# A change to a kernel

A Trainium2 kernel in Tile. Each change is traced through the code before it is run; then its result is given, and at the end why.

## The inputs

From the reference program:

~~~python
D_MODEL = 1024
BATCH = 1
SEQ = 512
DEPTH = 1
GRID_W = 64
NA_HEADS = 8
NA_HEAD_DIM = 64
NA_WIN_H_MAX = 8
NA_WIN_W = 16
NA_WIDTH = NA_HEADS * NA_HEAD_DIM
MLA_HEADS = 8
MLA_Q_RANK = 384
MLA_KV_RANK = 256
MLA_NOPE_DIM = 64
MLA_ROPE_DIM = 32
MLA_V_DIM = 64
MLA_WIDTH = MLA_HEADS * MLA_V_DIM
ROPE_BASE = 10000.0
Q_BLOCK = 128
MIX_WIDTH = NA_WIDTH + MLA_WIDTH
IN_PROJ_WIDTH = 3 * NA_WIDTH + MLA_Q_RANK + MLA_KV_RANK + MLA_ROPE_DIM
PEER_HEADS = 8
PEER_N_KEYS = 128
PEER_N_EXPERTS = PEER_N_KEYS * PEER_N_KEYS
PEER_KEY_DIM = 256
PEER_TOPK = 16
PEER_CHUNK = 128
PLE_DIM = 256
DN_ALPHA = float((2 * DEPTH) ** 0.25)
DN_BETA = float((8 * DEPTH) ** -0.25)
LN_EPS = 1e-5
kernel_name = "hybrid_na_mla_peer_deepnorm_block"
_drawn_inputs = setup_inputs
def setup_inputs(seed: int = 0) -> dict:
    key = jax.random.key(seed)
    ks = jax.random.split(key, 24)
    f32 = jnp.float32
    nrm = lambda k, shape, sc: jax.random.normal(k, shape, f32) * sc
    D = D_MODEL
    qd = MLA_NOPE_DIM + MLA_ROPE_DIM
    return {
        "x": nrm(ks[0], (BATCH, SEQ, D), 1.0),
        "p": nrm(ks[1], (DEPTH, BATCH, SEQ, PLE_DIM), 1.0),
        "emb_ln_g": 1.0 + nrm(ks[2], (D,), 0.02),
        "emb_ln_b": nrm(ks[3], (D,), 0.02),
        "w_in": nrm(ks[4], (DEPTH, D, IN_PROJ_WIDTH), D ** -0.5),
        "mla_q_norm_g": 1.0 + nrm(ks[5], (DEPTH, MLA_Q_RANK), 0.02),
        "mla_kv_norm_g": 1.0 + nrm(ks[6], (DEPTH, MLA_KV_RANK), 0.02),
        "w_uq": nrm(ks[7], (DEPTH, MLA_Q_RANK, MLA_HEADS * qd), MLA_Q_RANK ** -0.5),
        "w_ukv": nrm(ks[8], (DEPTH, MLA_KV_RANK, MLA_HEADS * (MLA_NOPE_DIM + MLA_V_DIM)), MLA_KV_RANK ** -0.5),
        "na_rpb": nrm(ks[9], (DEPTH, NA_HEADS, 2 * NA_WIN_H_MAX - 1, 2 * NA_WIN_W - 1), 0.5),
        "w_o": nrm(ks[10], (DEPTH, MIX_WIDTH, D), MIX_WIDTH ** -0.5 * DN_BETA),
        "ln1_g": 1.0 + nrm(ks[11], (DEPTH, D), 0.02),
        "ln1_b": nrm(ks[12], (DEPTH, D), 0.02),
        "peer_w_q": nrm(ks[13], (DEPTH, D, PEER_HEADS * PEER_KEY_DIM), D ** -0.5),
        "peer_sub_keys": nrm(ks[14], (DEPTH, 2, PEER_N_KEYS, PEER_KEY_DIM // 2), (PEER_KEY_DIM // 2) ** -0.5),
        "peer_u": nrm(ks[15], (DEPTH, PEER_N_EXPERTS, D), D ** -0.5),
        "peer_v": nrm(ks[16], (DEPTH, PEER_N_EXPERTS, D), DN_BETA * PEER_HEADS ** -0.5),
        "ple_w": nrm(ks[17], (DEPTH, PLE_DIM, D), PLE_DIM ** -0.5 * DN_BETA),
        "ple_gate_w": nrm(ks[18], (DEPTH, D, D), D ** -0.5),
        "ple_gate_b": nrm(ks[19], (DEPTH, D), 0.02),
        "ln2_g": 1.0 + nrm(ks[20], (DEPTH, D), 0.02),
        "ln2_b": nrm(ks[21], (DEPTH, D), 0.02),
    }
def setup_inputs(seed=0):
    import zlib
    import numpy as np
    out = dict(_drawn_inputs(seed))
    spreads = {}
    factors = {'mla_q_norm_g': 8.0,
     'mla_kv_norm_g': 8.0,
     'ple_gate_b': 28.182,
     'ln2_g': 8.746,
     'ln2_b': 8.128,
     'na_rpb': 4.672}
    for name, (base, spread) in spreads.items():
        noise = np.random.default_rng([zlib.crc32(name.encode()), seed]).standard_normal(out[name].shape)
        drawn = base * np.exp(spread * noise) if base else spread * noise
        out[name] = __import__('jax').numpy.asarray(drawn.astype(out[name].dtype))
    for name, factor in factors.items():
        out[name] = (out[name] * factor).astype(out[name].dtype)
    return out
~~~

## The kernel

This version passes the check below. Parts that the changes do not touch are left out, as marked.

~~~python
import math
from contextlib import ExitStack
import concourse.bass as bass
import concourse.tile as tile
from concourse import mybir
from concourse._compat import with_exitstack
from concourse.masks import make_identity
F32 = mybir.dt.float32
F32R = mybir.dt.float32r
I32 = mybir.dt.int32
F16 = mybir.dt.float16
U32 = mybir.dt.uint32
AF = mybir.ActivationFunctionType
OP = mybir.AluOpType
AX = mybir.AxisListType
PSUM = bass.MemoryType.PSUM
D = 1024
T = 512
GRID_W = 64
ROWS = 8
HEADS = 8
NK = 128
TOPK = 16
ALPHA = float(2.0 ** 0.25)
EPS = 1e-5
QD = 96
N_G = 128
N_D = T - N_G
N_S = 128
N_U = N_D - N_S
GT = 32
GB = 8
LEAD = 104
# ... lines 34 to 40 stand in the diff
BESIDE = 26
PRE = BESIDE
OWN = 1.2
OWN_G = 0.7
OWN_G_LATE = 4.0
SEAM = 7.0
WAIT = 8.4
OWN_LATE = 10.0
LATE = 0.57
OT = 8
OV = 5
W_SCALE = 32768.0
G_SPLIT = 1.0
OI_ACT = 2
SPLIT_OH, SPLIT_OJ = 1.0, 0.65
NEG = -1e30
NA_KEYS = 256
NA_FROM = (0, 64, 192, 256)
GATS = 8
NO_GATHER = 1
GE_AHEAD = 3
# ... lines 62 to 67 stand in the diff
GAP_SMALL, GAP_EDGE, GAP_SUMS, GAP_ROUTE = 96, 216, 128, 40
ROW_N = [TOPK // (a + 1) for a in range(TOPK)]
ROW_ST = [sum(ROW_N[:a]) for a in range(TOPK)]
N_CAND = sum(ROW_N)
@with_exitstack
def tile_encoder_layer(ctx: ExitStack, tc: tile.TileContext, A: dict, out: bass.AP):
    nc = tc.nc
    fixed = ctx.enter_context(tc.tile_pool(name="fixed", bufs=1))
    small = ctx.enter_context(tc.tile_pool(name="small", bufs=4))
    small.tile([128, GAP_SMALL], F32, name="gap", bufs=1)
    keep = ctx.enter_context(tc.tile_pool(name="keep", bufs=1))
    psH = ctx.enter_context(tc.tile_pool(name="psH", bufs=2, space=PSUM))
    wst = ctx.enter_context(tc.tile_pool(name="wst", bufs=2))
    dram = ctx.enter_context(tc.tile_pool(name="dram", bufs=1, space=bass.MemoryType.DRAM))
    edge = ctx.enter_context(tc.tile_pool(name="edge", bufs=1, side="right"))
    edge.tile([128, GAP_EDGE], F32, name="edge")
    ones = edge.tile([128, 128], F32, name="ones")
    nc.gpsimd.memset(ones, 1.0)
    ple_dram = dram.tile([4, 128, D], F32, name="ple_dram")
    ident = fixed.tile([128, 128], F32, name="ident")
    make_identity(nc, ident)
    def r32(ap):
        return ap.bitcast(F32)
    turned = []
    def split(hi, lo, src, scale=None):
        if scale is None:
            cut = nc.scalar.copy(hi, src), nc.vector.tensor_tensor(lo, src, r32(hi), op=OP.subtract)
            for ins, prev in zip(cut, turned):
                tc.add_manual_dep(ins.ins, prev.ins.name, mybir.DependencyInfo(mybir.DependencyClass.NoSync,
                                                                               mybir.DependencyReason.DATA),
                                  reason="order")
            return cut
        else:
            nc.scalar.mul(hi, src, scale)
            nc.vector.scalar_tensor_tensor(lo, src, scale, r32(hi), op0=OP.mult, op1=OP.subtract)
    def stream(src, shape, scale=None):
        raw = wst.tile([128] + shape, F32, name="raw", bufs=3)
        nc.sync.dma_start(raw, src)
        hi = wst.tile([128] + shape, F32R, name="whi")
        lo = wst.tile([128] + shape, F32R, name="wlo")
        cut = split(hi, lo, raw, scale)
        return (hi, lo, cut[0]) if cut else (hi, lo)
    def mm3(ps, a, b, start, stop):
        nc.tensor.matmul(ps, a[0], b[0], start=start, stop=False)
        nc.tensor.matmul(ps, a[0], b[1], start=False, stop=False)
        nc.tensor.matmul(ps, a[1], b[0], start=False, stop=stop)
    def rsqrt_refine(y, y0, v, t):
        nc.vector.tensor_tensor(t, v, y0, op=OP.mult)
        nc.vector.tensor_tensor(t, t, y0, op=OP.mult)
        nc.vector.tensor_scalar(t, t, -0.5, 1.5, op0=OP.mult, op1=OP.add)
        nc.vector.tensor_tensor(y, t, y0, op=OP.mult)
    def layer_norm(r, g, b, sums=None, scr=None):
        ys = small.tile([128, 8], F32, name="ln_y")
        ve, sd, y0, y, t, ss = (ys[:, i:i + 1] for i in range(6))
        mu = small.tile([128, 2], F32, name="ln_mu")
        if sums is None:
            st = small.tile([128, 2, 6], F32, name="ln_st")
            for i in range(2):
                nc.vector.bn_stats(st[:, i, :], r[:, i * 512:(i + 1) * 512])
            nc.vector.bn_aggr(mu, st)
            nc.vector.tensor_scalar(ve, mu[:, 1:2], EPS, None, op0=OP.add)
            neg = None
        else:
            neg = mu[:, 1:2]
            nc.vector.tensor_tensor(neg, sums[:, 0:1], sums[:, 1:2], op=OP.add)
            nc.vector.tensor_scalar(neg, neg, -1.0 / D, None, op0=OP.mult)
            sq = wst.tile([128, D], F32, name="raw", bufs=3) if scr is None else scr
            nc.scalar.activation(sq, r, AF.Square, bias=neg, accum_out=ss)
            nc.vector.tensor_scalar(ve, ss, 1.0 / D, EPS, op0=OP.mult, op1=OP.add)
        nc.scalar.sqrt(sd, ve)
        nc.vector.reciprocal(y0, sd)
        rsqrt_refine(y, y0, ve, t)
        if neg is None:
            nc.vector.scalar_tensor_tensor(r, r, mu[:, 0:1], g, op0=OP.subtract, op1=OP.mult)
        else:
            nc.vector.scalar_tensor_tensor(r, r, neg, g, op0=OP.add, op1=OP.mult)
        nc.vector.scalar_tensor_tensor(r, r, y, b, op0=OP.mult, op1=OP.add)
    def row_bcast(pool, src, name, bufs=1):
        t = pool.tile([128, D], F32, name=name, bufs=bufs)
        nc.sync.dma_start(t, bass.AP(tensor=src.tensor, offset=src.offset, ap=[[0, 128], [1, D]]))
# ... lines 148 to 152 left out
    at = pA.enter_context(tc.tile_pool(name="at", bufs=1))
    ps6 = pA.enter_context(tc.tile_pool(name="ps6", bufs=2, space=PSUM))
    def ps_tile(name, bufs=2):
# ... lines 156 to 194 left out
    def run_heads(kinds, feeds, at_unit):
# ... lines 196 to 198 left out
        def step():
            while feeds:
                if next(feeds[0][1], feeds) is not feeds:
                    return True
                feeds.pop(0)
            return False
        for i in range(-2, len(ids) + 1):
            if i + 2 < len(ids):
                u = ids[i + 2]
                while feeds and feeds[0][0] <= 4 * u[0] + u[1] and step():
                    pass
                probs[u] = kinds[u[0]][0](*u[1:])
            fed += kinds[ids[max(0, min(i, len(ids) - 1))][0]][3]
            while fed >= 1:
                step()
                fed -= 1
            if 0 <= i < len(ids):
                kd, m, b, hh = ids[i]
                if kd:
                    pts[ids[i]] = transposed([probs.pop(ids[i])], kinds[kd][2])
                elif hh:
                    pts[kd, m, b] = transposed([probs.pop((kd, m, b, x)) for x in range(2)], kinds[kd][2])
            if i >= 2 and i % 2 == 0:
                kd, m, b, _ = ids[i - 1]
                if kd:
                    kinds[kd][1](m, b, [pts.pop((kd, m, b, hh)) for hh in range(2)])
                elif b % 2:
                    kinds[kd][1](m, b, [pts.pop((kd, m, x)) for x in (b - 1, b)])
            if i in at_unit:
                at_unit[i]()
        while step():
            pass
# ... lines 231 to 236 left out
    with tc.tile_pool(name="ln0", bufs=1, reuse_waits="tile") as ln0, \
# ... lines 238 to 240 left out
        def value_weight(kk):
            raw = wst.tile([128, 2, 512], F32, name="raw", bufs=3) if kk < 3 else ln0.tile([128, 2, 512], F32,
                                                                                         name="vraw3")
            nc.sync.dma_start(raw, A["w_in"][kk * 256:(kk + 1) * 256, 1024:1536].rearrange("(k p) n -> p k n", p=128))
            vraw.append(raw)
# ... lines 246 to 268 left out
            ps = ps_tile("mm")
# ... lines 270 to 293 left out
        def norm_end(c):
            mu, ys = stats.pop(c)
# ... lines 296 to 299 left out
        def turn(c):
            out = []
            for g in range(2):
# ... lines 303 to 307 left out
                out.append((hTh[at_g], hTl[at_g], ps.rearrange("p (a b) -> p a b", b=128)))
# ... lines 309 to 393 left out
    def proj_T(ps, w, m=128):
        for _ in proj_steps(ps, w, m):
            pass
# ... lines 397 to 405 left out
    srcs.append(part_src(A["w_uv"], 0, 512, 2))
    for m in range(4):
        if m % 2 == 0:
            srcs.append(part_src(A["w_qr"], m // 2 * 256, 256, 3))
        srcs += [part_src(A["w_qn"], m * 128, 128, 3), part_src(A["w_uk"], m * 128, 128, 2)]
    ready = []
    def next_weight():
        w = ready.pop() if ready else stream(*srcs.pop(0))
        if srcs:
            ready.append(stream(*srcs.pop(0)))
        return w
    def latent_k(i, lat):
# ... lines 418 to 425 left out
        lat.append((cg, sq))
# ... lines 427 to 509 left out
        ps = ps_tile("mm")
# ... lines 511 to 518 left out
    def na_product(m, b, pts):
# ... lines 520 to 529 left out
        if b == 3:
            split(aTh[:, m, :], aTl[:, m, :], na_pv.pop(m))
# ... lines 532 to 562 left out
        px, py = ps_tile("pj"), ps_tile("pj")
# ... lines 564 to 567 left out
        nc.vector.tensor_tensor(py, py, sinT, op=OP.mult)
        nc.vector.tensor_tensor(t1, t1, py, op=OP.add)
# ... lines 570 to 598 left out
    def mla_scores(m, c, par):
        nonlocal n_sc
# ... lines 601 to 613 left out
    def mla_product(m, c, pts):
# ... lines 615 to 621 left out
        if c == 3:
            split(aTh[:, 4 + m, :], aTl[:, 4 + m, :], mla_pv.pop(m))
    def load_w2():
        for kk in range(4):
            raw = wst.tile([128, 2, 512], F32, name="raw", bufs=3)
            nc.sync.dma_start(raw, A["w_o"][kk * 256:(kk + 1) * 256, 512:1024].rearrange("(k p) n -> p k n", p=128))
            split(late_tiles["w2h"][:, 2 * kk:2 * kk + 2], late_tiles["w2l"][:, 2 * kk:2 * kk + 2], raw)
# ... lines 629 to 639 left out
    with tc.manual_schedule(engines={nc.tensor.engine}):
        lat_k = []
        for part in (latent_k(0, lat_k), latent_k(1, lat_k), na_proj(0)):
            for _ in part:
                pass
        norm = latent_k_norm(lat_k)
        next(norm)
        for _ in rope_key():
            pass
        next(norm)
# ... lines 650 to 655 left out
    ops = [ps_tile("mm"), ps_tile("mm"), ps_tile("pj"), ps_tile("pj")]
# ... lines 657 to 668 left out
    praw = wst.tile([128, 2, T], F32, name="raw", bufs=3)
# ... lines 670 to 683 left out
        ps = ps_tile("mm")
        for k in range(2):
            mm3(ps, (pTh[:, k, cs], pTl[:, k, cs]), (ple_w[0][:, k], ple_w[1][:, k]), k == 0, k == 1)
        pl = aw.tile([128, 512], F32, name="p_exp", bufs=4)
        nc.scalar.copy(pl, ps)
        nc.sync.dma_start(ple_dram[c, :, 512:1024], pl)
    p3.close()
    pA.close()
    NGC, NDC = N_G // 128, N_D // 128
    NTG = N_D // GT
    ts = slice(T - N_U, T)
    u_rows, v_rows = A["u_rows"], A["v_rows"]
    ge_dram = dram.tile([SPILL, 128, N_U], F32, name="ge_dram")
    g_dram = dram.tile([NTG, 128, 128 * GT], F32, name="g_dram")
    pB = ctx.enter_context(tc.tile_pool(name="pB", bufs=1, reuse_waits="tile"))
    base = [pB.tile([128, D], F32, name=f"base_{c}") if c < NGC else h[c] for c in range(4)]
    g_sel = pB.tile([128, NGC, 128], F32, name="g_sel")
    i_sel = pB.tile([128, NGC, 128], I32, name="i_sel")
    hdot = pB.tile([128, NGC, 128], F32, name="hdot")
    pB.tile([128, GAP_SUMS], F32, name="gap")
    ge_t = {}
    def expert_in(i):
        ps = psH.tile([128, 512], F32, name="hp")
        u = stream(A["uT"][i], [8, 128])
        turned[:] = u[2:]
        for k in range(8):
            mm3(ps[:, :N_U], (u[0][:, k], u[1][:, k]), (hTh[:, k, ts], hTl[:, k, ts]), k == 0, k == 7)
        ge = pB.tile([128, N_U], F32, name="ge", bufs=GES)
        nc.scalar.activation(ge, ps[:, :N_U], AF.Gelu)
        if i < SPILL:
            nc.sync.dma_start(ge_dram[i], ge)
        else:
            ge_t[i] = ge
    pX = ctx.enter_context(tc.tile_pool(name="pX", bufs=1, reuse_waits="tile"))
    pK = ctx.enter_context(tc.tile_pool(name="pK", bufs=1, reuse_waits="tile"))
    pW = ctx.enter_context(tc.tile_pool(name="pW", bufs=1, reuse_waits="tile"))
    whole = pW.tile([128, 8, N_U], F32, name="whole")
    pR = ExitStack()
    rt = pR.enter_context(tc.tile_pool(name="rt", bufs=1, reuse_waits="tile"))
    ps6 = pR.enter_context(tc.tile_pool(name="ps6b", bufs=2, space=PSUM, reuse_waits="tile"))
    v_all = rt.tile([128, 4, 8, 2, 16], F32, name="v_all")
    i_all = rt.tile([128, 4, 8, 2, 16], U32, name="i_all")
    rt.tile([128, GAP_ROUTE], F32, name="gap")
    iota_i = rt.tile([128, 128], I32, name="e1")
    nc.gpsimd.iota(iota_i, pattern=[[1, 128]], base=0, channel_multiplier=0)
    iota = edge.tile([128, 128], F32, name="iota")
    nc.vector.tensor_copy(iota, iota_i)
    start_c = rt.tile([128, 16, 8], F16, name="start_c")
    dst_c = rt.tile([128, 16, 8], F16, name="dst_c")
    count_c = rt.tile([128, 16, 8], F16, name="count_c")
    for a in range(16):
        nc.gpsimd.memset(start_c[:, a], float(ROW_ST[a]))
        nc.gpsimd.memset(dst_c[:, a], float(ROW_ST[a] - (ROW_ST[a - 1] if a else 0)))
        nc.gpsimd.memset(count_c[:, a], float(a))
    def top16(vals, idx, src, tmp):
        nc.vector.max(vals[:, 0:8], src)
        nc.vector.max_index(idx[:, 0:8], vals[:, 0:8], src)
        nc.vector.match_replace(tmp, vals[:, 0:8], src, LOW)
        nc.vector.max(vals[:, 8:16], tmp)
        nc.vector.max_index(idx[:, 8:16], vals[:, 8:16], tmp)
    rw = pR.enter_context(tc.tile_pool(name="rw", bufs=1, reuse_waits="tile"))
    h_s = rw.tile([128, D], F32, name="h_s")
    gb = rw.tile([128, D], F32, name="gb")
    for k in range(8):
        nc.gpsimd.tensor_tensor(whole[:, k, :], r32(hTh[:, k, ts]), r32(hTl[:, k, ts]), op=OP.add)
    pQ = ExitStack()
    rq = pQ.enter_context(tc.tile_pool(name="rq", bufs=1, reuse_waits="tile"))
    skT = rq.tile([128, 2, 128], F32, name="skT")
    rq.tile([128, 128], F32, name="tk_t", bufs=2)
    nc.sync.dma_start(skT, A["skT"])
    def sub_scores(g, ps):
        qT = rq.tile([128, 512], F32, name="q_t", bufs=2)
        nc.scalar.copy(qT, ps)
        pt = ps_tile("tr")
        for c in range(4):
            nc.tensor.matmul(pt[:, c * 128:(c + 1) * 128], qT[:, c * 128:(c + 1) * 128], skT[:, g % 2, :],
                             start=True, stop=True)
        s = rq.tile([128, 4, 128], F32, name="sc", bufs=3)
        nc.scalar.copy(s, pt.rearrange("p (c k) -> p c k", c=4))
        for c in range(4):
            tmp = rq.tile([128, 128], F32, name="tk_t", bufs=2)
            top16(v_all[:, c, g // 2, g % 2], i_all[:, c, g // 2, g % 2], s[:, c, :], tmp)
    pb = ExitStack()
# ... lines 767 to 783 stand in the diff
    for g in range(16):
        if g == 6:
            tc.keep_in_program_order(nc.sync.dma_start(gb, bass.AP(
                tensor=A["gate_b"].tensor, offset=A["gate_b"].offset, ap=[[0, 128], [1, D]])))
            nc.sync.dma_start(h_s, h[NGC])
        if g == 1:
            turned.extend(end_of_norm)
        w = stream(A["w_q"][:, g * 128:(g + 1) * 128].rearrange("(k p) n -> p k n", p=128), [8, 128])
        turned.clear()
        if g:
            i, t = next(homes)
            early[i] = t
            tc.keep_in_program_order(nc.sync.dma_start(t, A["uT"][i]))
        ps = ps_tile("mm", 4)
        if g < 2:
            first.append((w, ps))
            if g == 0:
                continue
            for lo in (0, 256):
                for w, ps in first:
                    for k in range(8):
                        mm3(ps[:, lo:lo + 256], (w[0][:, k], w[1][:, k]),
                            (hTh[:, k, lo:lo + 256], hTl[:, k, lo:lo + 256]), k == 0, k == 7)
            for j, (w, ps) in enumerate(first):
                sub_scores(j, ps)
            continue
        for k in range(8):
            mm3(ps, (w[0][:, k], w[1][:, k]), (hTh[:, k, :], hTl[:, k, :]), k == 0, k == 7)
        sub_scores(g, ps)
    pQ.close()
    rg = pR.enter_context(tc.tile_pool(name="rg", bufs=1, reuse_waits="tile"))
    rs = pR.enter_context(tc.tile_pool(name="rs", bufs=1, reuse_waits="tile"))
    def route(c, res):
        v = v_all[:, c]
        cand = rt.tile([128, 8, N_CAND], F32, name="cand")
        def v1(a, na, n):
            return v[:, :, 0, a:a + na].unsqueeze(3).to_broadcast([128, 8, na, n])
        def v2(na, n):
            return v[:, :, 1, 0:n].unsqueeze(2).to_broadcast([128, 8, na, n])
        a = 0
        while a < 16:
            na = sum(1 for x in ROW_N if x == ROW_N[a])
            n = ROW_N[a]
            o = cand[:, :, ROW_ST[a]:ROW_ST[a] + na * n].rearrange("p h (a n) -> p h a n", n=n)
            nc.vector.tensor_tensor(o, v1(a, na, n), v2(na, n), op=OP.add)
            a += na
        yield 1.3
        cv = rt.tile([128, 8, 16], F32, name="cv")
        ci = rt.tile([128, 8, 16], U32, name="ci")
        for hd in range(8):
            tmp = rt.tile([128, N_CAND], F32, name="tk_t2")
            top16(cv[:, hd], ci[:, hd], cand[:, hd, :], tmp)
            yield 0.8
        own = "s" if c == NGC else ""
        gw = g_sel[:, c, :] if c < NGC else rt.tile([128, 128], F32, name="gw" + own)
        g3 = gw.rearrange("p (h k) -> p h k", k=16)
        nc.vector.tensor_tensor(g3, cv, cv[:, :, 0:1].to_broadcast([128, 8, 16]), op=OP.subtract)
        at_c = rt.tile([128, 16, 8], F16, name="at_c")
        nc.vector.tensor_copy(at_c.rearrange("p k h -> p h k"), ci)
        ix = rt.tile([128, 2, 16, 8], F16, name="ix16")
        nc.vector.tensor_copy(ix.rearrange("p s k h -> p h s k"), i_all[:, c])
        d1 = rt.tile([128, 16, 8], F16, name="d1")
        nc.vector.tensor_copy(d1[:, 0], ix[:, 0, 0])
        nc.vector.tensor_tensor(d1[:, 1:16], ix[:, 0, 1:16], ix[:, 0, 0:15], op=OP.subtract)
        wide = [128, 16, 16, 8]
        def by_row(x):
            return x.unsqueeze(2).to_broadcast(wide)
        def by_pick(x):
            return x.unsqueeze(1).to_broadcast(wide)
        def row_sum(m, x, out):
            p = bt.tile(wide, F16, name="oh_j")
            nc.vector.tensor_tensor(p, m, by_row(x), op=OP.mult)
            n = 8
            while n > 1:
                nc.vector.tensor_tensor(p[:, 0:n], p[:, 0:n], p[:, n:2 * n], op=OP.add)
                n //= 2
            nc.vector.tensor_tensor(out, p[:, 0], p[:, 1], op=OP.add)
        gone(3)
        m = bt.tile(wide, F16, name="oh_i")
        nc.vector.tensor_tensor(m, by_pick(at_c), by_row(start_c), op=OP.is_ge)
        yield 2.4
        e1 = rt.tile([128, 128], F32, name="e1" + own)
        gone(4)
        row_sum(m, d1, e1.rearrange("p (h k) -> p k h", k=16))
        yield 2.4
        nc.scalar.activation(gw, gw, AF.Exp)
        first_c = rt.tile([128, 16, 8], F16, name="first_c")
        gone(5)
        row_sum(m, dst_c, first_c)
        yield 2.4
        nc.vector.tensor_tensor(at_c, at_c, first_c, op=OP.subtract)
        gone(6)
        m = bt.tile(wide, F16, name="oh_i")
        nc.vector.tensor_tensor(m, by_pick(at_c), by_row(count_c), op=OP.is_equal)
        gs = rt.tile([128, 16], F32, name="gs")[:, 0:8]
        nc.vector.reduce_sum(gs, g3, axis=AX.X)
        nc.vector.reciprocal(gs, gs)
        nc.vector.tensor_tensor(g3, g3, gs.unsqueeze(2).to_broadcast([128, 8, 16]), op=OP.mult)
        yield 2.0
        e2 = rt.tile([128, 128], F32, name="e2" + own)
        row_sum(m, ix[:, 1], e2.rearrange("p (h k) -> p k h", k=16))
        if c < NGC:
            nc.vector.scalar_tensor_tensor(i_sel[:, c, :], e1, 128.0, e2, op0=OP.mult, op1=OP.add)
        res.extend((e1, e2, gw))
        yield 2.5
    due = AHEAD
    nst = 0
    def run_pe(amount):
        nonlocal due
        due += amount * PACE
        while due > 0:
            done = next(pe_work, 1e9)
            due -= done
        if due < -1e6:
            due = 0.0
    def build_g_split(c, e1, e2, gw):
        nonlocal due, nst
        ps = ps_tile("tr")
        for i, x in enumerate((e1, e2, gw)):
            nc.tensor.transpose(ps[:, i * 128:(i + 1) * 128], x, ident)
        due -= 0.35
        yield None
        e32 = bt.tile([128, 3, 128], F32, name="eT", bufs=1)
        ne = e32[:, 2]
        eT = e32[:, 0:2].rearrange("p a b -> p (a b)").bitcast(F16).rearrange("p (x g s t) -> p x g s t", x=2, s=2, t=OT)
        keys, wt = eT[:, 0], eT[:, 1]
        pairs = bt.tile([128, 128, 2], F16, name="ne", bufs=1)
        nc.vector.tensor_copy(keys.rearrange("p g s t -> p s g t"),
                              ps[:, 0:256].rearrange("p (s g t) -> p s g t", s=2, t=OT))
        w = ps[:, 256:384].rearrange("p (g t) -> p g t", t=OT)
        nc.scalar.mul(wt[:, :, 0], w, W_SCALE)
        nc.scalar.mul(ne, ps[:, 0:128], -1.0)
        nc.vector.tensor_copy(pairs, iota.unsqueeze(2).to_broadcast([128, 128, 2]))
        nc.vector.scalar_tensor_tensor(wt[:, :, 1], w, W_SCALE, wt[:, :, 0], op0=OP.mult, op1=OP.subtract)
        yield 1.2
        np_ = OT // 2
        def products(q, oh, oj):
            out = []
            for r in range(OT // 4):
                ps = ps_tile("tr")
                for i in range(4):
                    a, b = divmod(4 * r + i, 2)
                    for part in range(2):
                        nc.tensor.matmul(ps[:, i * 128:(i + 1) * 128], oj[:, part, a, :, b], oh[:, a, :, b],
                                         start=(part == 0), stop=(part == 1))
                out.append(ps)
            return out
# ... lines 931 to 937 stand in the diff
                x = OT * q % GT + 4 * r
                nc.scalar.mul(stage[:, :, x:x + 4], ps.rearrange("p (t i) -> p i t", t=4), 1.0 / W_SCALE)
            if (q + 1) * OT % GT == 0:
                g = (c - NGC) * (128 // GT) + q * OT // GT
                nc.scalar.dma_start(g_dram[g], stage.rearrange("p i t -> p (i t)"))
        stage = None
        ahead = None
        wide = [128, 2 * np_, 128, 2]
        for q in range(128 // OT):
            oh = bt.tile(wide, F16, name="oh_i")
            by_v = [128, 2 * np_ - OI_ACT, 128, 2]
            nc.vector.tensor_tensor(oh[:, OI_ACT:], pairs.unsqueeze(1).to_broadcast(by_v),
                                    keys[:, q].rearrange("p s (a b) -> p (s a) b", b=2)[:, OI_ACT:].unsqueeze(2)
                                    .to_broadcast(by_v), op=OP.is_equal)
            for i in range(2 * OI_ACT):
                nc.scalar.activation(oh[:, i // 2, :, i % 2], iota, AF.Abs, bias=ne[:, OT * q + i:OT * q + i + 1])
            nc.scalar.activation(oh[:, 0:OI_ACT], oh[:, 0:OI_ACT], AF.Relu, bias=1.0, scale=-1.0)
            if ahead:
                sums = products(*ahead)
                due -= G_SPLIT
            yield SPLIT_OH
            oj = bt.tile([128, 2, np_, 128, 2], F16, name="oh_j")
            for part in range(2):
                nc.vector.tensor_tensor(oj[:, part], oh[:, np_:],
                                        wt[:, q, part].rearrange("p (a b) -> p a b", b=2).unsqueeze(2)
                                        .to_broadcast([128, np_, 128, 2]), op=OP.mult)
                if part == 0:
                    yield SPLIT_OJ
            if ahead:
                leave(ahead[0], sums)
            ahead = (q, oh, oj)
            yield SPLIT_OJ
        sums = products(*ahead)
        due -= G_SPLIT
        yield 0.3
        leave(ahead[0], sums)
    def build_g(c, e1, e2, gw, first):
        nonlocal due, nst
        ps = ps_tile("tr")
        for i, x in enumerate((e1, e2, gw)):
            nc.tensor.transpose(ps[:, i * 128:(i + 1) * 128], x, ident)
        due -= 0.35
        yield None
        eT = bt.tile([128, 3, 128], F32, name="eT", bufs=1)
        nc.vector.tensor_copy(eT, ps[:, 0:384].rearrange("p (a b) -> p a b", b=128))
        yield 0.6
        ne = bt.tile([128, 128], F32, name="ne", bufs=1)
        nc.scalar.mul(ne, ps[:, 0:128], -1.0)
        def products(q, oi, oj):
            out = []
            for r in range(OT // 4):
                ps = ps_tile("tr")
                for i in range(4):
                    nc.tensor.matmul(ps[:, i * 128:(i + 1) * 128], oj[:, 4 * r + i, :], oi[:, 4 * r + i, :],
                                     start=True, stop=True)
                out.append(ps)
            return out
# ... lines 995 to 1001 stand in the diff
                x = OT * q % GT + 4 * r
                nc.scalar.copy(stage[:, :, x:x + 4], ps.rearrange("p (t i) -> p i t", t=4))
            if (q + 1) * OT % GT == 0:
                g = (c - NGC) * (128 // GT) + q * OT // GT
                if c == NGC:
                    nc.scalar.copy(first_g[:, g], stage[:, SPILL:SPILL + GB, :])
                nc.scalar.dma_start(g_dram[g], stage.rearrange("p i t -> p (i t)"))
        stage = None
        ahead = None
        for q in range(128 // OT):
            t0 = OT * q
            oi = bt.tile([128, OT, 128], F32, name="oh_i")
            nc.vector.tensor_tensor(oi[:, 0:first], iota.unsqueeze(1).to_broadcast([128, first, 128]),
                                    eT[:, 0, t0:t0 + first].unsqueeze(2).to_broadcast([128, first, 128]),
                                    op=OP.is_equal)
            for i in range(first, OT):
                nc.scalar.activation(oi[:, i], iota, AF.Abs, bias=ne[:, t0 + i:t0 + i + 1])
            nc.scalar.activation(oi[:, first:OT], oi[:, first:OT], AF.Relu, bias=1.0, scale=-1.0)
            if ahead:
                sums = products(*ahead)
                due -= 1.8
            yield 0.15 * first
            oj = bt.tile([128, OT, 128], F32, name="oh_j")
            for i in range(OT):
                nc.vector.tensor_scalar(oj[:, i], iota, eT[:, 1, t0 + i:t0 + i + 1], eT[:, 2, t0 + i:t0 + i + 1],
                                        op0=OP.is_equal, op1=OP.mult)
                if i == OT // 2 - 1:
                    yield 0.257 * OT / 2
            if ahead:
                leave(ahead[0], sums)
            ahead = (q, oi, oj)
            yield 0.257 * OT / 2
        sums = products(*ahead)
        due -= 1.8
        yield 0.3
        leave(ahead[0], sums)
    def rows(ix, x, dots, ks):
        for k in ks:
            u = (rg if k % 5 == 2 else wst).tile([128, D], F32, name=("whi", "wlo", "row", "whi", "wlo")[k % 5], bufs=1 if k % 5 == 2 else 2)
            nc.gpsimd.indirect_dma_start(out=u[:], out_offset=None, in_=u_rows,
                                         in_offset=bass.IndirectOffsetOnAxis(ap=ix[:, k:k + 1], axis=0))
            nc.vector.tensor_tensor_reduce(u, u, x, op0=OP.mult, op1=OP.add, accum_out=dots[:, k:k + 1], scale=1.0,
                                           scalar=0.0)
            yield 1.17
    def own_rows(e1, e2, gw):
        ix = rs.tile([128, 128], I32, name="s_ix")
        nc.vector.scalar_tensor_tensor(ix, e1, 128.0, e2, op0=OP.mult, op1=OP.add)
        dots = rs.tile([128, 128], F32, name="s_dot")
        yield 0.4
        yield from rows(ix, h_s, dots, range(128))
        nc.scalar.activation(dots, dots, AF.Gelu)
        yield 0.0
        nc.vector.tensor_tensor(gw, gw, dots, op=OP.mult)
    v_cut = {}
    def beside():
        nonlocal due
        raw = []
        for k, x in enumerate(rows(i_sel[:, 0, :], h[0], hdot[:, 0, :], range(BESIDE))):
            if k == BESIDE - 12:
                due -= SEAM
            if k in (BESIDE - 12, BESIDE - 5):
                n = len(raw)
                raw.append(rw.tile([128, D], F32, name="h_s" if n else "gb"))
                nc.sync.dma_start(raw[n], v_rows[(SPILL + n) * 128:(SPILL + n + 1) * 128, :])
            yield x
        for n in range(2):
            hi = wst.tile([128, D], F32R, name="whi")
            lo = wst.tile([128, D], F32R, name="wlo")
            split(hi, lo, raw[n])
            v_cut[n] = hi, lo
            yield 1.2
# ... lines 1073 to 1098 stand in the diff
        if 0 <= k < KEPT_K:
            if k % 2 == 0:
                name = ("g_raw", "g_raw", "g_hi", "g_lo")[k // 2]
                kept.append(pK.tile([128, 2, N_U], F32, name=name, bufs=2 if k < 4 else 1))
            ge = kept[k // 2][:, k % 2]
        else:
            ge = pB.tile([128, N_U], F32, name="ge", bufs=GES)
        nc.scalar.activation(ge, ps[:, :N_U], AF.Gelu)
        if i < SPILL:
            nc.scalar.dma_start(ge_dram[i], ge)
        else:
            ge_t[i] = ge
    last = []
    def lead_block():
        fill()
        if not raws:
            return
        nonlocal u_done
        i, raw = raws.pop(0)
        ps = psH.tile([128, 512], F32, name="hp") if gating else ps_tile("mm", 4)
        for k in range(8):
            nc.tensor.matmul(ps[:, :N_U], raw[:, k], whole[:, k, :], start=(k == 0), stop=(k == 7))
            if k == 3 and last:
                leave_u(*last.pop())
            if k % 2 and tasks:
                tasks.pop(0)()
# ... lines 1125 to 1130 stand in the diff
            f()
            due += share * PACE
        return task
    def nothing():
        pass
    def gate_raw(j):
        raw = pK.tile([128, 512], F32, name="g_raw", bufs=2)
        k = j % 8
        nc.sync.dma_start(raw, A["gate_w"][k * 128:(k + 1) * 128, j // 8 * 512:(j // 8 + 1) * 512])
        return raw
    def gate_cut(raw):
        hi = pK.tile([128, 512], F32R, name="g_hi")
        lo = pK.tile([128, 512], F32R, name="g_lo")
# ... lines 1144 to 1150 stand in the diff
        def begin(c):
            nc.vector.tensor_tensor(gps[c], gps[c], gb[:, hs], op=OP.add)
        def middle(c):
            nc.scalar.activation(gps[c], gps[c], AF.Tanh, scale=0.5)
        def end(c):
            z = gps[c]
            nc.vector.scalar_tensor_tensor(z, z, 1.0, pl[:, c], op0=OP.add, op1=OP.mult)
            nc.vector.scalar_tensor_tensor(base[c][:, hs], h[c][:, hs], ALPHA, z, op0=OP.mult, op1=OP.add)
        for c in range(4):
            load(c)
        for c in range(7):
            if c < 4:
                tasks.append(on_vector(0.6, lambda c=c: begin(c)))
            if 1 <= c < 5:
                tasks.append(lambda c=c: middle(c - 1))
            if c >= 3:
# ... lines 1167 to 1174 stand in the diff
            yield from lead_block()
        for j in range(16):
            if j % 8 == 0:
                while tasks:
                    tasks.pop(0)()
                gps = [ps_tile("mm", 4) for _ in range(4)]
            k = j % 8
            for c in range(4):
                cs = slice(c * 128, (c + 1) * 128)
                mm3(gps[c], (hTh[:, k, cs], hTl[:, k, cs]), w, k == 0, k == 7)
                yield PRODUCT_G
            if j + 1 < 16:
                w, cut = gate_cut(graw.pop(0))
                if j + 2 < 16:
                    graw.append(gate_raw(j + 2))
                tasks[0:0] = [cut[0], nothing, cut[1]]
            if k == 7:
                gate_end(gps, slice(j // 8 * 512, j // 8 * 512 + 512))
                yield from lead_block()
                yield from lead_block()
            yield from lead_block()
        while tasks:
            yield from lead_block()
        gating = False
        while True:
            n = len(raws)
            yield from lead_block()
            if not n and not raws:
                break
        while tasks:
            tasks.pop(0)()
        if last:
            leave_u(*last.pop())
    pe_work = gate_and_leads()
    own, own_due = None, 0.0
    def run(steps, share=0.0, n=2):
        nonlocal own_due
        for amount in steps:
            if amount is None:
                for _ in range(n if own else 0):
                    run_pe(next(own, 0.0))
                continue
            run_pe(amount)
            own_due += amount * share
            while own and own_due > 0:
                x = next(own, None)
                if x is None or not x:
                    own_due = -1e9
                    break
                run_pe(x)
                own_due -= x
    with tc.manual_schedule(engines={nc.vector.engine, nc.scalar.engine, nc.tensor.engine, nc.sync.engine,
                                     nc.gpsimd.engine}):
        fill()
        held = []
        run(route(NGC, held))
        own = own_rows(*held)
        run_pe(next(own))
        own_due = -OWN_LATE
        for c in range(NGC + 1, 4):
            res = []
            if c > NGC + 1:
                run(route(0, []), OWN)
            run(route(c, res), OWN)
            if c > NGC + 1:
                run_pe(WAIT)
            run(build_g_split(c, *res), OWN)
        own_due = 1e9
        run([0.0], 1.0)
        side = beside()
        run_pe(next(side))
        for _ in own:
            pass
        own = None
        run_pe(LAG)
        first_g = pX.tile([128, NTG, GB, GT], F32, name="gt1")
        nc.sync.dma_start(first_g[:, 128 // GT:].rearrange("p g i t -> p g (i t)"),
                          g_dram[128 // GT:, :, SPILL * GT:(SPILL + GB) * GT].rearrange("g p x -> p g x"))
        build = build_g(NGC, *held, OV)
        next(build)
        run_pe(next(side))
        own = side
        own_due = -OWN_G_LATE
        run(build, OWN_G)
# ... lines 1259 to 1262 left out
    pV = ctx.enter_context(tc.tile_pool(name="pV", bufs=1, side="right", reuse_waits="tile"))
    def load_g(n, q, t, opens):
        i = order[n]
        if opens:
            if n // GB % 2 == 0:
                t = pX.tile([128, NTG, GB, GT], F32, name="gt1")
# ... lines 1269 to 1274 left out
    def block_of_u(n):
        i = n - KEPT + LEAD
        return i if LEAD <= i < 128 else None
    def in_wst(n):
        return n % 2 and KEPT + 128 - LEAD < n < 124
    def load_v(n):
        raw = wst.tile([128, D], F32, name="raw", bufs=3) if in_wst(n) else pV.tile([128, D], F32, name="v_raw", bufs=3)
        nc.sync.dma_start(raw, v_rows[order[n] * 128:(order[n] + 1) * 128, :])
        return raw
# ... lines 1284 to 1323 left out
    with tc.manual_schedule(engines={nc.vector.engine, nc.scalar.engine, nc.tensor.engine, nc.sync.engine,
                                     nc.gpsimd.engine}):
        gating = True
        gt_next = first_g
        v_next = {n: load_v(n) for n in (2, 3, 4)}
        for _ in pe_work:
            pass
    done, spent = PRE, 0
    with tc.manual_schedule(engines={nc.vector.engine, nc.sync.engine}):
        for n, i in enumerate(order):
            if n % GB == 0:
                gt = gt_next
            if n < 128 - GB:
                for q in range(4):
                    if n % GB == (GB // 2 - 1 + q if n < KEPT + 128 - LEAD + 4 else GB - 2 + q // 2):
                        gt_next = load_g(n // GB * GB + GB, 3 - q if n < GB else q, gt_next, q == 0)
            if n not in v_cut:
                raw = v_next.pop(n, None) or load_v(n)
# ... lines 1342 to 1345 left out
            elif n in (124, 125):
                vh = wst.tile([128, D], F32R, name="whi")
                vl = wst.tile([128, D], F32R, name="wlo")
                a2 = wst.tile([128, 2, N_D], F32R, name="raw", bufs=3)
                ah, al = a2[:, 0], a2[:, 1]
            else:
                if in_wst(n):
                    vh = wst.tile([128, D], F32R, name="whi")
                    vl = wst.tile([128, D], F32R, name="wlo")
# ... lines 1355 to 1363 left out
            ge = ge_t.pop(i)
# ... lines 1365 to 1367 left out
            if n not in v_cut:
                split(vh, vl, raw)
            turned.clear()
            cut = split(ah.rearrange("p (g t) -> p g t", t=GT), al.rearrange("p (g t) -> p g t", t=GT), a)
            turned.append(cut[0])
            late.append((n, ah, al, vh, vl))
# ... lines 1374 to 1382 left out
            upto = min(len(steps), PRE + math.ceil((len(steps) - PRE) * spent / (128 - (1 - LATE) * LEAD - 3 - NO_GATHER)))
# ... lines 1384 to 1403 left out
def _layout(inputs):
    import numpy as np
    I = {k: np.asarray(v) for k, v in inputs.items()}
    perm = np.arange(T).reshape(ROWS, GRID_W).T.reshape(-1)
    A = {}
# ... lines 1409 to 1411 left out
        A[n] = I[n]
    for n in ("ln1_g", "ln1_b", "ln2_g", "ln2_b"):
        A[n] = I[n][0]
# ... lines 1415 to 1458 left out
    A["uT"] = I["peer_u"][0].reshape(128, 128, 8, 128).transpose(0, 3, 2, 1)
# ... lines 1460 to 1466 left out
    A, perm = _layout(inputs)
# ... lines 1468 to 1480 left out
~~~

## The check

Each version is built for the chip and then run in the instruction-level simulator with its race detector on. The run must end, and the outputs must be finite and agree with the reference within bounds. A version can fail by a data race, a semaphore race, a deadlock, NaN or inf, wrong values, a read of memory that it has not written, or a refusal by the build. The simulator fills memory that was never written with NaN and refuses most reads of bytes that still belong to an earlier tile. Tile gives a tile its slot at its first write; tiles of one tag take their slots in the order in which the code first writes them, while other ready work may be reordered; a deadlock over slots is found when the kernel is built.

## Change 1, to the kernel above

~~~diff
--- before.py
+++ after.py
@@ -34,7 +34,7 @@
 SPILL = 88
 KEPT = 12
 KEPT_K = 8
-FIRST = 8
+FIRST = 40
 PACE = 1.1
 AHEAD = 14.0
 LAG = 6.0
@@ -62,6 +62,7 @@
 GES = 8
 RAWS = 4
 EARLY = 15
+LAST_IN = {"gt1": 44, "bs0": 22, "bs1": 27}
 LOW = -3.0e38
 FEED_NA = 3.1
 FEED_LAT = 1.1
@@ -767,17 +768,21 @@
     bt = pb.enter_context(tc.tile_pool(name="bt", bufs=2, side="right", reuse_waits="tile"))
     bs = [pb.enter_context(tc.tile_pool(name=f"bs{x}", bufs=1, side="right", reuse_waits="tile")) for x in range(2)]
     early, u_done = {}, 0
+    idle, home_of, last_in = {n: [] for n in LAST_IN}, {}, {}
     def early_homes():
         t = pX.tile([128, 3, 8, 128], F32, name="gt1")
         for i in range(3):
+            home_of[i] = "gt1", t[:, i]
             yield i, t[:, i]
         for x in range(2):
             t = bs[x].tile([128, 4, 8, 128], F32, name="g_st")
             for i in range(4):
+                home_of[7 + 4 * x + i] = f"bs{x}", t[:, i]
                 yield 7 + 4 * x + i, t[:, i]
         for i, name in ((3, "oh_i"), (6, "oh_i"), (4, "oh_j"), (5, "oh_j")):
             yield i, bt.tile([128, 8, 128], F32, name=name)
     def gone(i):
+        i = last_in.get(i, i)
         assert u_done > i, "the tile still holds a block of U"
     homes = early_homes()
     first = []
@@ -931,7 +936,7 @@
         def leave(q, sums):
             nonlocal stage, nst
             if q * OT % GT == 0:
-                gone(7 + 4 * min(nst, 1) + 3)
+                gone(f"bs{nst % 2}")
                 stage = bs[nst % 2].tile([128, 128, GT], F32, name="g_st")
                 nst += 1
             for r, ps in enumerate(sums):
@@ -995,7 +1000,7 @@
         def leave(q, sums):
             nonlocal stage, nst
             if q * OT % GT == 0:
-                gone(7 + 4 * min(nst, 1) + 3)
+                gone(f"bs{nst % 2}")
                 stage = bs[nst % 2].tile([128, 128, GT], F32, name="g_st")
                 nst += 1
             for r, ps in enumerate(sums):
@@ -1073,26 +1078,38 @@
     PRODUCT_U, PRODUCT_G = 0.49 * N_U / 288, 0.69
     raws = []
     tasks = []
-    gating = True
-    loaded = 0
+    gating = False
+    loaded = rings = 0
     def load_u():
-        nonlocal loaded
-        if loaded in early:
-            raws.append((loaded, early[loaded]))
-            loaded += 1
-        elif loaded < LEAD:
-            if loaded % RAWS == RAWS - 1:
-                raw = rg.tile([128, 8, 128], F32, name="raw_u")
+        nonlocal loaded, rings
+        i = loaded
+        if i in early:
+            raw = early[i]
+            if i in home_of:
+                last_in[home_of[i][0]] = i
+        else:
+            name = next((n for n in idle if idle[n] and i <= LAST_IN[n]), None)
+            if name:
+                raw = idle[name].pop(0)
+                home_of[i] = name, raw
+                last_in[name] = i
             else:
-                raw = wst.tile([128, 8, 128], F32, name="raw", bufs=3)
-            raws.append((loaded, raw))
-            ins = nc.sync.dma_start(raw, A["uT"][loaded])
-            if loaded == EARLY:
+                if sum(r[0] not in home_of and r[0] not in early for r in raws) == RAWS:
+                    return False
+                if rings % RAWS == RAWS - 1:
+                    raw = rg.tile([128, 8, 128], F32, name="raw_u")
+                else:
+                    raw = wst.tile([128, 8, 128], F32, name="raw", bufs=3)
+                rings += 1
+            ins = nc.sync.dma_start(raw, A["uT"][i])
+            if i == EARLY:
                 tc.keep_in_program_order(ins)
-            loaded += 1
+        raws.append((i, raw))
+        loaded += 1
+        return True
     def fill():
-        while sum(r[0] not in early for r in raws) < RAWS and loaded < LEAD:
-            load_u()
+        while loaded < LEAD and load_u():
+            pass
     kept = []
     def leave_u(i, ps):
         k = i - SPILL
@@ -1125,6 +1142,9 @@
             yield PRODUCT_U
         last.append((i, ps))
         u_done = i + 1
+        if i in home_of:
+            name, t = home_of[i]
+            idle[name].append(t)
     def on_vector(share, f):
         def task():
             nonlocal due
@@ -1144,7 +1164,7 @@
         return (hi, lo), [lambda: nc.scalar.copy(hi, raw),
                           on_vector(0.6, lambda: nc.vector.tensor_tensor(lo, raw, r32(hi), op=OP.subtract))]
     def gate_end(gps, hs):
-        gone(2)
+        gone("gt1")
         pl = pX.tile([128, 4, 512], F32, name="gt1")
         def load(c):
             nc.sync.dma_start(pl[:, c], ple_dram[c, :, hs])
@@ -1167,8 +1187,10 @@
                 tasks.append(on_vector(1.2, lambda c=c: end(c - 3)))
     def gate_and_leads():
         nonlocal gating
-        graw = [gate_raw(0), gate_raw(1)]
         for n in range(FIRST):
+            if n == FIRST - 4:
+                graw = [gate_raw(0), gate_raw(1)]
+                gating = True
             if n == FIRST - 2:
                 w, cut = gate_cut(graw.pop(0))
                 tasks.extend([cut[0], nothing, cut[1]])
~~~

### Trace

1. The hunks in order.
   - `FIRST` goes from 8 to 40.
   - `LAST_IN` is new: gt1 44, bs0 22, bs1 27.
   - `idle`, `home_of` and `last_in` are new. `early_homes` records eleven slices of `gt1` (pX) and `g_st` (bs0, bs1). `gone` maps a home name to its last block.
   - Both `leave` functions now call `gone(f"bs{nst % 2}")`.
   - `gating` starts False, so early blocks take PSUM tag `mm`, not `hp`. `load_u` may reuse an idle slice, and ring tiles (wst `raw`, rg `raw_u`) are chosen by `rings`, not by block number.
   - `lead_block` returns a finished slice to `idle`.
   - `gate_end` calls `gone("gt1")`.
   - `graw` and `gating = True` move to n = 36.

2. Names and shapes. `home_of[i] = "gt1", t[:, i]` holds a [128, 8, 128] F32 view, and `A["uT"][i]` has the same shape, so `raw[:, k]` stays a [128, 128] operand. The homes loop takes 15 items (g = 1..15): 3 + 8 + 4. The home blocks 0..2 and 7..14 enter `last_in` in the first `fill()`, so the keys exist before any `gone("...")`. `graw` is set at n = 36 and first used at n = 38. No new tile is added, so SBUF does not grow.

3. `load_u` by hand. The first fill takes 0..14 from `early`, setting last_in gt1 = 2, bs0 = 10, bs1 = 14. Blocks 15, 16, 17 go to wst `raw` and 18 to `raw_u`; four ring blocks are outstanding, so it returns False. After blocks 0, 1, 2 finish, 19, 20, 21 go into gt1. Blocks 3..6 live in `bt` and return nothing. After 7, block 22 goes into bs0 (22 <= 22). After 8, 9, 10 the next is 23, over bs0's limit, and the ring is full. After 11..14, blocks 23..26 go into bs1. After 15..18 the ring takes 27..30; after 19..21 gt1 takes 31..33; after 27..30 the ring takes 34..37; after 31..33 gt1 takes 38..40; after 34..37 the ring takes 41..44. After 38, block 45 exceeds 44 and waits for the ring. Final values: gt1 40, bs0 22, bs1 26. `raws` never empties early and stays in ascending order.

4. Can a reload overwrite a slice still being multiplied? A slice enters `idle` after all eight matmuls of its block are emitted, and the next `fill()` writes it. The DMA follows those reads in program order, on the same tile, so the generated dependency makes it wait for PE. That wait points backwards only, so no cycle forms. Slices of one tile are disjoint.

5. Ring depth: wst `raw` has three buffers and `raw_u` one. A fifth ring block is loaded only when fewer than four ring blocks sit in `raws`, hence after the oldest has been popped and its matmuls emitted. The period of four in `rings` matches 3 + 1, whichever block numbers fall between. Home blocks are excluded from the count by `r[0] not in home_of`. Closed.

6. Are the `bt` blocks gone in time? Each product yields 0.49·256/288 = 0.4356, eight per block. Supply is 14 + 1.1·A. At `gone(3)`, A = 7.7, supply 22.5, 52 yields, u_done 6. At `gone(4)`, A = 10.1: 58 yields, u_done 7. At `gone(5)`: 64 yields, u_done 7. At `gone(6)`, A = 14.9: 70 yields, u_done 8. All hold.

7. Does the first stage tile take bs0 too early?
   - Route(1) gives 19.4, the first own step 0.4, route(2) 19.4. Own rows give ceil(13.28/1.17) = 12 steps, 14.04. A = 53.24.
   - Up to `leave(0, ...)` in q = 1: two rows at `None` (2.34), main 1.2 + 2.3 + 1.65 = 5.15, own five rows (5.85). A = 66.58.
   - Supply is 14 + 73.24 − 0.35 − 1.0 = 85.9, or 198 yields. u_done is 24, above 22, so the assert holds by two blocks.
   - `loaded` is far above 22, so no later block can choose bs0.

   bs1 follows four rounds later, each net about 4.6, some 42 yields more: u_done about 29, above 26. Later calls compare with the same fixed numbers. Closed.

8. gt1 and `pl`. Forty blocks are emitted before j = 0; j = 0..6 add one each, and `gate_end` at j = 7 runs first, so u_done is 47 against last_in 40. Loading is past 44, so nothing writes the old tile after `pl` takes the slot.

9. PSUM. Blocks 0..35 take `mm` (four buffers), each read by `leave_u` at k = 3 of the next block. Block 35 is drained during block 36, which already uses `hp`. At j = 0 the four `gps` tiles find all earlier `mm` readers emitted. While the gates hold four `mm`, blocks use the two `hp` buffers with at most one undrained. `products` uses `tr`. No bank is shared by live tiles.

10. Do the delayed gates collide with later owners of `gb`, `gt1` or `g_raw`?
   - `beside` writes v rows into a new `gb`, and `first_g` takes `gt1`. If `begin` or `end` tasks came after, slot waits would point forward.
   - Gate work ends at about block 60: 60·3.485 + 64·0.69 = 253. `on_vector` adds up to 24·1.1 = 26 of supply, so about 227–253 is needed from the rest.
   - Before `beside`, main A is 19.8 + 19.4 + 38.3 + 19.4 + 19.4 + 8.4 + 38.3 = 163.0 and own rows 149.8. Supply is 14 + 344.1 − 32.7 = 325.
   - That exceeds the need by more than 70, so both gate halves are emitted before `gb` is replaced. `first_g` comes after both gate halves too.

   `kept` takes `g_raw`, `g_hi`, `g_lo` only from block 88, after the gates.

11. Gate operands. `end` writes `base[c]`, which for c >= 1 is `h[c]`. Own rows read `h_s`, copied at g = 6, and `beside` reads `h[0]`, while c = 0 writes `base_0`. Delaying `end` removes no value from a reader. `cut` tasks queued at n = 38 are popped during block 38, before j = 0 reads `w`. Twelve tasks after j = 15 need three blocks at four pops each, and three follow.

12. Block 15 now sits in wst `raw` and block 18 in `raw_u`. The `raw` slots were last used by `w_q` streams, read by emitted splits. `raw_u` waits for the `rq` region, whose readers are all earlier. Both waits point backwards. `keep_in_program_order` still gets block 15's DMA.

13. The tail. Total PE work and total supply are unchanged, so the position of `pe_work` at the final section, where `gating = True` is set, should be about as before. Lines 1259–1262 are left out, but they are untouched.

14. Weighing. No certain fault was found. The riskiest new access is the reuse of bs0 by block 22 just before `stage` takes the slot; `gone(f"bs{nst % 2}")` with u_done 24 against 22 closes it. Next is the late reading of `gb`, closed by the supply of 325 against about 253. The forecast is that the version passes; the remaining doubt lies in builder ordering and the unprinted lines.

Verdict before the run: it passes the check (chance of passing: 86 in 100).

### Result

The version passed the check. It also gave the right result on a Trainium2 chip.

## Why change 1 passed

A near version deadlocked:

~~~text
DeadlockException: Deadlock detected!
Tile g_raw_5746 (needed by I-5747, InstDMACopy from kernel.py::1159) is waiting for a slot of tag 'g_raw' (without tag= or offset=, a tile's tag is its name) of pool 'pK' (bufs=2); all of that tag's slots are held by g_raw_5431, g_raw_5646.
Tile mm_5620 (needed by I-5636, InstMatmult from kernel.py::112) is waiting for a slot of tag 'mm' (without tag= or offset=, a tile's tag is its name) of pool 'ps6b' (bufs=4); all of that tag's slots are held by mm_5566, mm_5617, mm_5618, mm_5619.
[cut]
~~~

From that version to this one:

~~~diff
--- before.py
+++ after.py
@@ -1191,9 +1191,9 @@
             if n == FIRST - 4:
                 graw = [gate_raw(0), gate_raw(1)]
+                gating = True
             if n == FIRST - 2:
                 w, cut = gate_cut(graw.pop(0))
                 tasks.extend([cut[0], nothing, cut[1]])
             yield from lead_block()
-        gating = True
         for j in range(16):
             if j % 8 == 0:
~~~

The fragile place is the handover of the four PSUM slots of tag `mm` to the gates. With `gating` starting False, the changed kernel sends early blocks of U to `ps_tile("mm", 4)`. A block's PSUM tile is read only by `leave_u`, emitted at `k == 3` of the next block. At j = 0 `gps = [ps_tile("mm", 4) for _ in range(4)]` needs all four slots.

In the passing version `gating = True` stands at `n == FIRST - 4`. Block 36 already takes `hp`, and block 35, the last in `mm`, is drained during block 36. Blocks 36 to 39 use `hp`, so the `mm` slots are free of U.

The near version set `gating = True` after the loop. Block 39 then sat in `mm`, and its `leave_u` was emitted only in the lead block after the j = 0 products. The message fits: mm_5620 (needed by a matmul) is likely the fourth of `gps`, 5617 to 5619 the first three, and mm_5566 likely block 39. The fourth gate product waits for a slot whose reader comes later in the manual order.

The g_raw_5746 wait is likely a consequence: `gate_raw(j + 2)` needs a slot whose cut comes behind the stalled products. The rule comes from the code's order and the message: in the manual order, a slot's last reader must not come behind work that waits for the first write that needs the slot.

The trace in hindsight. The forecast was right. Step 9 decided it: "Block 35 is drained during block 36, which already uses `hp`" is exactly what the near version lacked. The recount agrees: 52, 58, 64 and 70 yields in step 6; 85.9 of supply, 198 yields and `u_done` 24 against 22 in step 7; 47 against 40 in step 8; 325 against about 253 in step 10. Step 14 named the bs0 reuse as riskiest, while the near run broke at `mm`; it did not name the placement of `gating = True`. Step 12 guessed at the `rq` region and earlier `raw` users. The pass settles that build doubt and the asserts in `gone`, and the chip run gave the right result.

To carry over. When a manual schedule moves work whose PSUM tile is drained one block late onto a tag that a later phase takes whole, check that the switch to another tag comes at least one block before that phase, so the last tile's reader is emitted before the phase's first write needs its slot.
